# A change to a kernel

A Trainium2 kernel in Tile. Each change is traced through the code before it is run; then its result is given, and at the end why.

## The inputs

From the reference program:

~~~python
D_MODEL = 1024
BATCH = 1
SEQ = 256
DEPTH = 2
DEC_BATCH = 8
DEC_SEQ = 1
PAST_LEN = 256
PAGE_SIZE = 128
HEAD_DIM = D_MODEL // 16
HEADS_PER_GROUP = 4
ATTN_GROUPS = ((128, 1), (512, 4), (2048, 16))
N_GROUPS = len(ATTN_GROUPS)
N_HEADS = N_GROUPS * HEADS_PER_GROUP
ATTN_WIDTH = N_HEADS * HEAD_DIM
POOL_WINDOWS = (2, 4, 8, 16)
POOL_WIDTH = D_MODEL // 4
POOL_GROUP_DIM = POOL_WIDTH // len(POOL_WINDOWS)
POOL_STATE = max(POOL_WINDOWS) - 1
D_FF = ((8 * D_MODEL // 3 + 127) // 128) * 128
N_MOD = 9
IN_WIDTH = 3 * ATTN_WIDTH + POOL_WIDTH + 2 * D_MODEL
EPS = 1e-6
kernel_name = "hybrid_dilated_pool_decoder_step"
_drawn_inputs = setup_inputs
def setup_inputs(seed: int = 0) -> dict:
    key = jax.random.key(seed)
    ks = jax.random.split(key, 32)
    f32 = jnp.float32
    def nrm(k, shape, s):
        return jax.random.normal(k, shape, f32) * s
    def cshape(w):
        return (DEPTH, DEC_BATCH, min(w, PAST_LEN), HEADS_PER_GROUP, HEAD_DIM)
    w0, w1, w2 = ATTN_GROUPS[0][0], ATTN_GROUPS[1][0], ATTN_GROUPS[2][0]
    return {
        'x_prompt': nrm(ks[0], (BATCH, SEQ, D_MODEL), 1.0),
        'x_sample': nrm(ks[1], (DEC_BATCH, DEC_SEQ, D_MODEL), 1.0),
        'cache_k_g0': nrm(ks[2], cshape(w0), 1.0),
        'cache_v_g0': nrm(ks[3], cshape(w0), 1.0),
        'cache_k_g1': nrm(ks[4], cshape(w1), 1.0),
        'cache_v_g1': nrm(ks[5], cshape(w1), 1.0),
        'cache_k_g2': nrm(ks[6], cshape(w2), 1.0),
        'cache_v_g2': nrm(ks[7], cshape(w2), 1.0),
        'state_pool': nrm(ks[8], (DEPTH, DEC_BATCH, POOL_STATE, POOL_WIDTH), 1.0),
        'c_prompt': nrm(ks[9], (BATCH, D_MODEL), 1.0),
        'c_sample': nrm(ks[10], (DEC_BATCH, D_MODEL), 1.0),
        'w_ada': nrm(ks[11], (DEPTH, D_MODEL, N_MOD * D_MODEL), 0.5 * D_MODEL ** -0.5),
        'b_ada': nrm(ks[12], (DEPTH, N_MOD * D_MODEL), 0.02),
        'norm_g': 1.0 + nrm(ks[13], (DEPTH, 3, D_MODEL), 0.02),
        'ffn_w1': nrm(ks[14], (DEPTH, 2, D_MODEL, 2 * D_FF), D_MODEL ** -0.5),
        'ffn_w2': nrm(ks[15], (DEPTH, 2, D_FF, D_MODEL), D_FF ** -0.5),
        'w_in': nrm(ks[16], (DEPTH, D_MODEL, IN_WIDTH), D_MODEL ** -0.5),
        'q_norm_g': 1.0 + nrm(ks[17], (DEPTH, HEAD_DIM), 0.02),
        'k_norm_g': 1.0 + nrm(ks[18], (DEPTH, HEAD_DIM), 0.02),
        'w_oa': nrm(ks[19], (DEPTH, ATTN_WIDTH, D_MODEL), ATTN_WIDTH ** -0.5),
        'pool_w': nrm(ks[20], (DEPTH, len(POOL_WINDOWS), POOL_GROUP_DIM, POOL_GROUP_DIM), POOL_GROUP_DIM ** -0.5),
        'pool_scale': 1.0 + nrm(ks[21], (DEPTH, POOL_WIDTH), 0.02),
        'w_op': nrm(ks[22], (DEPTH, POOL_WIDTH, D_MODEL), POOL_WIDTH ** -0.5),
        'w_out': nrm(ks[23], (DEPTH, D_MODEL, D_MODEL), D_MODEL ** -0.5),
    }
def setup_inputs(seed=0):
    import zlib
    import numpy as np
    out = dict(_drawn_inputs(seed))
    spreads = {}
    factors = {'norm_g': 2.829, 'q_norm_g': 48.531, 'k_norm_g': 8.665, 'pool_scale': 8.0}
    for name, (base, spread) in spreads.items():
        noise = np.random.default_rng([zlib.crc32(name.encode()), seed]).standard_normal(out[name].shape)
        drawn = base * np.exp(spread * noise) if base else spread * noise
        out[name] = __import__('jax').numpy.asarray(drawn.astype(out[name].dtype))
    for name, factor in factors.items():
        out[name] = (out[name] * factor).astype(out[name].dtype)
    return out
~~~

## The kernel

This version passes the check below. Parts that the changes do not touch are left out, as marked.

~~~python
import heapq
from contextlib import ExitStack
import concourse.bass as bass
import concourse.tile as tile
from concourse import mybir
from concourse._compat import with_exitstack
F32 = mybir.dt.float32
F32R = mybir.dt.float32r
I32 = mybir.dt.int32
AF = mybir.ActivationFunctionType
OP = mybir.AluOpType
AX = mybir.AxisListType
PSUM = bass.MemoryType.PSUM
P = 128
D = 1024
KC = 8
FF = 2816
FC = 22
NP = 256
NS = 8
NT = NP + NS
DEPTH = 2
EPS = 1e-6
SEGS = ((0, 32), (32, 16), (48, 4))
PIECES = (([(0, 0, 13)], 0, 13), ([(0, 0, 13)], 13, 13), ([(0, 0, 6), (1, 6, 7)], 26, 13),
          ([(1, 0, 9), (2, 9, 4)], 39, 13))
ADA_RUNS = ((18, 6), (0, 6), (8, 6), (8, 6), (0, 6))
ADA_AT = ((2, 4, 6, 7, 9, 10, 12, 13, 15, 16, 18, 19, 21, 22, 24, 25, 27, 28), (),
          (61, 63, 65, 67, 69, 71, 73, 75), (95, 98, 101, 104, 107, 110, 113, 116), ())
# ... lines 30 to 36 stand in the diff
               ("use", 2, 0), ("mm", 1, 1), ("mm", 1, 2), ("norm", 2), ("mm", 2, 0), ("mm", 2, 2),
               ("mm", 2, 1), ("split", 3))
SLOPES = [2.0 ** (-8.0 * h / 12) for h in range(1, 13)]
C_DIST = 0
C_BO = C_DIST + 3 * 256
C_CNT = C_BO + 36
C_I2 = C_CNT + 2 * 16
C_FM = C_I2 + 64
C_G = C_FM + 2
C_PM = C_G + 16
C_BLK = C_PM + 2
C_NEG = C_BLK + 128
# ... lines 49 to 57 left out
R_QG = R_G + DEPTH * 24
R_KG = R_QG + DEPTH
R_PS = R_KG + DEPTH
R_N = R_PS + DEPTH * 2
class Clock:
# ... lines 63 to 66 left out
    def free(self, what):
        while self.free_at.get(what, 0.0) > self.t:
            yield min(self.free_at[what] - self.t, 0.3)
    def hold(self, what, eng=None):
        self.free_at[what] = eng.t + self.LATENCY if eng else 1e9
# ... lines 72 to 74 left out
    def run(self, until):
        while self.tasks and self.tasks[0][0] <= until:
            _, n, gen = heapq.heappop(self.tasks)
# ... lines 78 to 87 left out
class Engine:
    def __init__(self, eng, clock, fixed, each):
        self.eng, self.clock, self.fixed, self.each, self.t = eng, clock, fixed, each, 0.0
# ... lines 91 to 99 left out
    def done(self):
        return max(0.0, self.t - self.clock.t) + Clock.LATENCY
class Weights:
    RAW, HI, LO = 3, 4, 4
    def __init__(self, nc, act, vec, src, extra, raw_pool, hi_pool, lo_pool, on_tile):
        self.nc, self.A, self.V = nc, act, vec
        self.rp, self.hp, self.lp = raw_pool, hi_pool, lo_pool
        self.on_tile, self.bufs = on_tile, self.HI
        self.src, self.slot, self.tiles = [], [], src.shape[0]
# ... lines 109 to 113 left out
        self.raw, self.hi, self.lo = {}, {}, {}
        self.loaded = self.high = self.low = self.seen = 0
    def load_to(self, n):
        while self.loaded < min(n, self.n):
            t = self.rp.tile([P, 16 * 128], F32, name="wraw")
            self.nc.sync.dma_start(t, self.src[self.loaded])
            self.raw[self.loaded] = t
            self.loaded += 1
    def half(self, i):
        return self.raw[self.slot[i // 2]][:, (i % 2) * 1024:(i % 2) * 1024 + 1024]
    def high_to(self, n):
        while self.high < min(n, 2 * self.tiles):
            i = self.high
            self.load_to(self.slot[i // 2] + 1)
            self.hi[i] = self.hp.tile([P, 1024], F32R, name="whi", bufs=self.bufs)
            self.A.copy(self.hi[i], self.half(i))
            self.high += 1
    def low_to(self, n):
        while self.low < min(n, 4 * self.tiles):
            i, c = self.low // 2, self.low % 2 * 512
            self.high_to(i + 1)
            if c == 0:
                self.lo[i] = self.lp.tile([P, 1024], F32R, name="wlo", bufs=self.bufs)
            self.V.tensor_tensor(self.lo[i][:, c:c + 512], self.half(i)[:, c:c + 512],
                                         self.hi[i][:, c:c + 512].bitcast(F32), op=OP.subtract)
# ... lines 139 to 151 left out
def decoder_step_kernel(ctx: ExitStack, tc: tile.TileContext, wts, ada0, ada, xin, first_in, consts_in, sel_in,
# ... lines 153 to 155 left out
    pool = lambda name, bufs, **kw: ctx.enter_context(tc.tile_pool(name=name, bufs=bufs, **kw))
    cst = pool("cst", 1)
# ... lines 158 to 166 left out
    ps_sc = pool("ps_sc", 2, space=PSUM)
    ps_tr = pool("ps_tr", 1, space=PSUM)
    ps_oo = pool("ps_oo", 1, space=PSUM)
    ctx.enter_context(tc.manual_schedule())
    clock = Clock()
    V = Engine(nc.vector, clock, 0.12, 1.04e-3)
    A = Engine(nc.scalar, clock, 0.15, 0.86e-3)
    G = Engine(nc.gpsimd, clock, 0.15, 2.2e-3)
    fc = cst.tile([P, F_N], F32, name="fc")
    nc.scalar.dma_start(fc, first_in)
    par = cst.tile([P, R_N], F32, name="par")
# ... lines 178 to 184 stand in the diff
    sc_t = fc[:, F_C:F_C + KC * 32].rearrange("p (k t) -> p k t", t=32)
    A.activation(sc_t, sc_t, AF.Silu)
    qg8 = cst.tile([P, DEPTH], F32, name="qg8")
    cst1 = ones_d[:, 0:1]
    acc = cst.tile([P, 288], F32, name="acc")
    G.memset(acc[:, NT:288], 1.0)
    mods = [modp.tile([P, 9, KC, 9], F32, name="mods") for _ in range(DEPTH)]
    ada_order = [(l, k, q) for l in range(DEPTH) for k in range(9) for q in range(4)][8:]
    in_stream, in_fill = [], []
    for n, (s_, f_) in enumerate(ADA_RUNS):
        in_stream.append([ada_order.pop(0) for _ in range(s_)])
        in_fill += [ada_order.pop(0) for _ in range(f_)]
# ... lines 197 to 200 left out
    def ada_load(n, pool_, tag, bufs):
        for _ in range(n):
            if in_fill:
                a = in_fill.pop(0)
                t = pool_.tile([P, 2, 4, 256], F32, name="araw", tag=tag, bufs=bufs)
# ... lines 206 to 211 left out
    def ada_use(n, ps_pool, tag):
        done = []
        for _ in range(min(n, len(ada_raw))):
            (l, k, q), t = ada_raw.pop(0)
            pa = ada_acc_tile(q, ps_pool, tag)
            for r in range(2):
                for c in range(4):
                    nc.tensor.matmul(pa[32 * c:32 * c + 32], sc_t[:, 2 * q + r], t[:, r, c],
                                     start=(q + r == 0), stop=(q == 3 and r == 1), tile_position=(0, 32 * c))
            clock.t += 0.93
            if q == 3:
                done.append((l, k, 0, KC, pa))
        return done
    def ada_extra(s_, a):
        ada_raw.insert(0, (a, W.raw.pop(s_).rearrange("p (k c n) -> p k c n", k=2, c=4)))
        done = ada_use(1, ps_ada, "pa")
        yield 1.5
        for d in done:
            ada_finish(*d)
    def ada_steps(l, k, m0, m1, pa):
        n = m1 - m0
        tt = sml.tile([P, KC, 32], F32, name="tt", bufs=1)
        V.transpose(tt[:, 0:n].rearrange("p m t -> p (m t)"), pa)
        yield
        dst = mods[l][:, k, m0:m1]
        b = par[:, R_B + l * 72 + k * 8 + m0:R_B + l * 72 + k * 8 + m1]
        V.tensor_tensor(dst, tt[:, 0:n, 0:9], b.unsqueeze(2).to_broadcast([P, n, 9]), op=OP.add)
        yield
        if k % 3 == 1:
            g = par[:, R_G + l * 24 + (k // 3) * 8 + m0:R_G + l * 24 + (k // 3) * 8 + m1]
            V.scalar_tensor_tensor(dst, dst, 1.0, g.unsqueeze(2).to_broadcast([P, n, 9]),
                                           op0=OP.add, op1=OP.mult)
        elif k % 3 == 2:
            V.tensor_scalar(dst, dst, 0.5, None, op0=OP.mult)
    def ada_finish(*args):
        for _ in ada_steps(*args):
            pass
    class Filler:
        def __init__(self, pool_):
            self.pool, self.n, self.step, self.done = pool_, 0, 0, []
# ... lines 252 to 258 left out
        def use(self):
            self.step += 1
            self.done += ada_use(2, ps_sc, "sc") if self.step < 3 else ada_use(2, ps_ada, "pa")
        def finish(self):
            while self.done:
                ada_finish(*self.done.pop(0))
    now = {}
    copies = []
    for kv in range(2):
        copies.append((og0[kv], cg0[kv]))
        for src, dst in ((cg1, og1), (cg2, og2)):
            for i in range(4):
                copies.append((dst[kv, :, 2 * i:2 * i + 2], src[kv, :, 2 * i:2 * i + 2]))
# ... lines 272 to 274 left out
    def on_tile(t):
        l, u = divmod(t, wts.shape[0] // DEPTH)
        for n, a in enumerate(at_tile.get(t, [])):
# ... lines 278 to 280 left out
        if t == 1:
            nc.sync.dma_start(cc, consts_in)
# ... lines 283 to 289 left out
    W = Weights(nc, A, V, wts, {t + 1: [ada_src(*n) for n in v] for t, v in at_tile.items()}, rawp, hip, lop, on_tile)
    def rsqrt(v, y, t, a, side=iter(())):
        V.tensor_scalar(t, v.bitcast(I32), 1, None, op0=OP.logical_shift_right)
        next(side, None)
        V.tensor_scalar(y.bitcast(I32), t, -1.0, 1595932665.0, op0=OP.mult, op1=OP.add)
        next(side, None)
        V.scalar_tensor_tensor(a, y, -0.703952253, y, op0=OP.mult, op1=OP.mult)
        next(side, None)
        V.tensor_tensor(a, a, v, op=OP.mult)
        next(side, None)
        V.scalar_tensor_tensor(y, a, 0.703952253 * 2.38924456, y, op0=OP.add, op1=OP.mult)
        next(side, None)
        V.tensor_tensor(a, y, y, op=OP.mult)
        next(side, None)
        V.tensor_tensor(a, a, v, op=OP.mult)
        next(side, None)
        V.scalar_tensor_tensor(a, a, -10.0 / 3.0, a, op0=OP.add, op1=OP.mult)
        next(side, None)
        V.scalar_tensor_tensor(y, a, 5.0, y, op0=OP.add, op1=OP.mult)
    def sumsq(m):
        if m == 0:
            A.activation(acc[:, 0:NT], x[:, 0], AF.Square)
            return
        sq = sml.tile([P, NT], F32, name="sq", bufs=4)
        A.activation(sq, x[:, m], AF.Square)
        yield 0.0 if m == KC - 1 else A.done()
        V.scalar_tensor_tensor(acc[:, 0:NT], acc[:, 0:NT], EPS * D / P if m == KC - 1 else 0.0, sq,
                                       op0=OP.add, op1=OP.add)
    def rms(side=iter(())):
        ps = ps_oo.tile([P, 288], F32, name="oo")
        nc.tensor.matmul(ps, ones_d, acc, start=True, stop=True)
        vt = sml.tile([P, 9, 32], F32, name="vt", bufs=1)
        next(side, None)
        V.transpose(vt.rearrange("p b r -> p (b r)"), ps)
        return vt
    def rms_rows(vt, side=iter(())):
        y = sml.tile([P, 9], F32, name="ny")
        rsqrt(vt[:, :, 0], y, sml.tile([P, 9], I32, name="nt"), sml.tile([P, 9], F32, name="na"), side)
        rb = sml.tile([P, 9, 32], F32, name="rb", bufs=1)
        rb = rb.rearrange("p b r -> p (b r)")
        V.transpose(rb, y.unsqueeze(2).to_broadcast([P, 9, 32]))
        return rb
    def h_samples(l, i, m0, m1):
        md = mods[l]
        n = m1 - m0
        hs = sml.tile([P, KC, NS], F32, name="hs")[:, 0:n]
        sh = md[:, 3 * i, m0:m1, 1:9]
        V.tensor_tensor(hs, x[:, m0:m1, NP:NT], md[:, 3 * i + 1, m0:m1, 1:9], op=OP.mult)
        rb, hi, lo = yield
        h, lw = hi[:, m0:m1, NP:NT], lo[:, m0:m1, NP:NT]
        V.tensor_tensor(hs, hs, rb[:, NP:NT].unsqueeze(1).to_broadcast([P, n, NS]), op=OP.mult)
        yield
        V.tensor_tensor(h, hs, sh, op=OP.add)
        yield
        V.tensor_tensor(hs, hs, sh, op=OP.add)
        V.tensor_tensor(lw, hs, h.bitcast(F32), op=OP.subtract)
    def h_scale(l, i, m, rb, t):
        V.scalar_tensor_tensor(t, x[:, m, 0:NP], mods[l][:, 3 * i + 1, m, 0:1], rb[:, 0:NP],
                                       op0=OP.mult, op1=OP.mult)
    def h_shift(l, i, m, hi, t):
        A.activation(hi[:, m, 0:NP], t, AF.Identity, bias=mods[l][:, 3 * i, m, 0:1])
    def h_low(l, i, m, hi, lo, t):
        V.scalar_tensor_tensor(lo[:, m, 0:NP], t, mods[l][:, 3 * i, m, 0:1],
                                       hi[:, m, 0:NP].bitcast(F32), op0=OP.add, op1=OP.subtract)
    def new_h():
        return hp.tile([P, KC, NT], F32R, name="h_hi"), hp.tile([P, KC, NT], F32R, name="h_lo")
    def norm_mod(l, i, pool_, fill):
        fill.use()
        smp = h_samples(l, i, 0, KC)
        def before():
            if fill.done and fill.done[0][1] == 3 * i + 1:
                yield from ada_steps(*fill.done.pop(0))
# ... lines 362 to 364 left out
        vt = rms(side)
        fill.use()
        fill.use()
        rb = rms_rows(vt, side)
# ... lines 369 to 371 left out
        for m in range(KC):
            ts.append(pool_.tile([P, NP], F32, name="ht", tag="ft", bufs=8))
# ... lines 374 to 377 left out
            if m in ON_POOL:
                G.tensor_tensor(ts[m], ts[m], mods[l][:, 3 * i, m, 0:1].to_broadcast([P, NP]), op=OP.add)
                G.tensor_tensor(lo[:, m, 0:NP], ts[m], hi[:, m, 0:NP].bitcast(F32), op=OP.subtract)
# ... lines 381 to 390 left out
    def mm(ps, b, ops):
        n = len(ops)
        for k, (ah, al) in enumerate(ops):
# ... lines 394 to 397 left out
    def mm_late(chunks, ops):
        n = len(ops)
        held = []
        for k, (ah, al) in enumerate(ops):
            for ps, b in chunks:
                held.append((k in ON_POOL, k, ps, block(ps, b + k, ah, k == 0), al))
        held.sort(key=lambda v: v[:2])
        for _, k, ps, wh, al in held:
# ... lines 406 to 408 left out
    def act_table(f):
        t = sml.tile([P, 1], F32, name="tab")
        A.activation(t, cst1, f)
    def acc_tile():
        return ps_mm.tile([P, NT], F32, name="mm")
    def residual(l, k, m, ps):
        g = mods[l][:, k, m]
        t = sml.tile([P, NS], F32, name="rs")
        V.scalar_tensor_tensor(x[:, m, 0:NP], ps[:, 0:NP], g[:, 0:1], x[:, m, 0:NP],
                                       op0=OP.mult, op1=OP.add)
        V.tensor_tensor(t, ps[:, NP:NT], g[:, 1:9], op=OP.mult)
        V.tensor_tensor(x[:, m, NP:NT], x[:, m, NP:NT], t, op=OP.add)
# ... lines 421 to 423 left out
    def ffn(l, i, b, h, nxt):
        hh, hl = h
        with tc.tile_pool(name="ffn", bufs=1) as fp:
# ... lines 427 to 435 left out
            def gated(c, pg, pu, s, a):
                A.activation(s, pg, AF.Silu)
                V.tensor_tensor(a, s, pu, op=OP.mult)
                yield V.done()
                A.copy(ah[:, c], a)
                G.tensor_tensor(al[:, c], a, ah[:, c].bitcast(F32), op=OP.subtract)
            for c in range(FC):
# ... lines 443 to 453 left out
                s = fp.tile([P, NT], F32, name="fsi", tag="ft", bufs=8)
                a = fp.tile([P, NT], F32, name="fa", tag="ft", bufs=8)
# ... lines 456 to 467 left out
    def mixer(l, b, h):
        hh, hl = h
        mp = ctx.enter_context(ExitStack())
        mp_ = mp.enter_context(tc.tile_pool(name="mix", bufs=1))
        ax = ExitStack()
        at = ax.enter_context(tc.tile_pool(name="att", bufs=1))
# ... lines 474 to 476 left out
        oh = mp_.tile([P, 6, NT], F32R, name="oh")
        ol = mp_.tile([P, 6, NT], F32R, name="ol")
        ph = mp_.tile([P, 2, NT], F32R, name="ph")
        pl = mp_.tile([P, 2, NT], F32R, name="pl")
        rows = at.tile([P, 14, NT], F32, name="rows")
        qn = tg[:, 10:16]
        n16 = 16 + NP
        sqkv = at.tile([P, 9, 64], F32, name="sqkv")
        yq = at.tile([P, NT], F32, name="yq", tag="z")
        def kv_load(src, i):
            _, s0, n = PIECES[i]
            t = at.tile([P, n * 64], F32, name="kv", bufs=2)
            nc.sync.dma_start(t, src[l, :, s0 * 64:(s0 + n) * 64])
            return t
        def qk_chunk(j, ps, ss):
            dst = qn[:, j] if j < 6 else rows[:, j - 6]
            g = qg8[:, l:l + 1] if j < 6 else par[:, R_KG + l:R_KG + l + 1]
            sq = sml.tile([P, NT], F32, name="sq", bufs=4)
            A.activation(sq, ps, AF.Square)
            A.activation(dst, ps, AF.Copy, scale=g)
            st["sq"].append(sq)
            if j % 4 < 3:
                return
            yield A.done()
            i = j // 4
            for c in range(4):
                nc.tensor.matmul(ss[32 * c:32 * c + 32], cc[:, C_BO + 4 - 2 * i:C_BO + 36 - 2 * i], st["sq"].pop(0),
                                 start=(i == 0), stop=(i == 2), tile_position=(0, 32 * c))
            clock.t += 0.5
            if j == 11:
                clock.spawn(qk_norm(ss))
        def qk_norm(ss):
            v = at.tile([P, NT], F32, name="vq", tag="s", bufs=4)
            V.tensor_scalar(v, ss, EPS, None, op0=OP.add)
            t = at.tile([P, NT], I32, name="tq", tag="s", bufs=4)
            rsqrt(v, yq, t, t.bitcast(F32))
            yh, ys = [at.tile([P, NT], F32R, name="yr", tag="s", bufs=4) for _ in range(2)]
# ... lines 514 to 544 stand in the diff
                z = at.tile([P, 3, 4, 2, NS, 2], F32, name="z", tag="z")
                for e in range(2):
                    fm = cc[:, C_FM + e:C_FM + e + 1]
                    for q in range(2):
                        V.tensor_scalar(z[:, :, :, q, :, e],
                                                src[:, c0 + q:c0 + 6:2, NP:NT].unsqueeze(2).to_broadcast([P, 3, 4, NS]),
                                                fm, None, op0=OP.mult)
                yield V.done()
                yield from clock.free("tr")
                pz = ps_tr.tile([P, 3, 64], F32, name="tr")
                for i in range(3):
                    nc.tensor.matmul(pz[:, i], z[:, i].rearrange("p s a b c -> p (s a b c)"),
                                     cc[:, C_I2:C_I2 + 64], start=True, stop=True)
                clock.t += 0.65
                V.tensor_copy(sqkv[:, t:t + 3], pz)
                clock.hold("tr", V)
            s55 = at.tile([P, 55], F32, name="s55")
            for i, (gs, s0, n) in enumerate(PIECES):
                yield from kv_wait()
                kk = kv.pop(0)[0].rearrange("p (s d) -> p s d", d=64)
                for g, a0, n_ in gs:
                    G.tensor_tensor(kk[:, a0:a0 + n_], kk[:, a0:a0 + n_],
                                            sqkv[:, g].unsqueeze(1).to_broadcast([P, n_, 64]), op=OP.mult)
                yield G.done()
                V.tensor_reduce(s55[:, s0:s0 + n], kk, axis=AX.X, op=OP.add)
                clock.spawn(kv_next(), V.done())
            sp = at.tile([P, 3, 64], F32, name="sp")
            V.tensor_tensor(sp, sqkv[:, 3:6], sqkv[:, 0:3], op=OP.mult)
            V.tensor_reduce(s55[:, 52:55], sp, axis=AX.X, op=OP.add)
            V.tensor_tensor(s55, s55, cc[:, C_SB:C_SB + 55], op=OP.add)
            m1 = at.tile([P, 1], F32, name="m1")
            V.tensor_reduce(m1, s55, axis=AX.X, op=OP.max)
            yield V.done()
            yield from clock.free("tr")
            pt = ps_tr.tile([P, P], F32, name="tr")
            nc.tensor.transpose(pt, m1.to_broadcast([P, P]), ident)
            mb = at.tile([P, P], F32, name="mb")
            V.tensor_tensor(mb, pt, cc[:, C_NEG:C_NEG + 128], op=OP.add)
            nm = at.tile([P, 1], F32, name="nm")
            V.tensor_reduce(nm, mb, axis=AX.X, op=OP.max, negate=True)
            clock.hold("tr", V)
            yield V.done()
            p55 = at.tile([P, 55], F32, name="p55")
            l1 = at.tile([P, 1], F32, name="l1")
            A.activation(p55, s55, AF.Exp, bias=nm, accum_out=l1)
            yield A.done()
            yield from clock.free("tr")
            pt = ps_tr.tile([P, 1], F32, name="tr")
            nc.tensor.matmul(pt, cc[:, C_BLK:C_BLK + 128], l1, start=True, stop=True)
            rl = at.tile([P, 1], F32, name="rl")
            V.reciprocal(rl, pt)
            clock.hold("tr", V)
            V.tensor_scalar(p55, p55, rl, None, op0=OP.mult)
            os = at.tile([P, 3, 64], F32, name="os", tag="sp")
            o2 = at.tile([P, 64], F32, name="o2")
            for g in range(3):
                V.tensor_scalar(os[:, g], sqkv[:, 6 + g], p55[:, 52 + g:53 + g], None, op0=OP.mult)
            yield V.done()
            for i, (gs, s0, n) in enumerate(PIECES):
                yield from kv_wait()
                vv = kv.pop(0)[0].rearrange("p (d s) -> p d s", s=n)
                for g, a0, n_ in gs:
                    w = vv[:, :, a0:a0 + n_]
                    G.tensor_tensor(w, w, p55[:, s0 + a0:s0 + a0 + n_].unsqueeze(1).to_broadcast([P, 64, n_]),
                                            op=OP.mult)
                yield G.done()
                for g, a0, n_ in gs:
                    V.tensor_reduce(o2, vv[:, :, a0:a0 + n_], axis=AX.X, op=OP.add)
                    V.tensor_tensor(os[:, g], os[:, g], o2, op=OP.add)
                clock.spawn(kv_next(), V.done())
            zo = at.tile([P, 3, 2, 64], F32, name="zo", tag="z")
            for e in range(2):
                V.tensor_scalar(zo[:, :, e], os, cc[:, C_PM + e:C_PM + e + 1], None, op0=OP.mult)
            yield V.done()
            yield from clock.free("tr")
            po = ps_tr.tile([P, 6, NS], F32, name="tr")
            for g in range(3):
                nc.tensor.matmul(po[:, 2 * g:2 * g + 2].rearrange("p a b -> p (a b)"),
                                 zo[:, g].rearrange("p a b -> p (a b)"),
                                 cc[:, C_G:C_G + 16], start=True, stop=True)
            A.copy(oh[:, :, NP:NT], po)
            clock.hold("tr")
            yield A.done()
            V.tensor_tensor(ol[:, :, NP:NT], po, oh[:, :, NP:NT].bitcast(F32), op=OP.subtract)
            clock.hold("tr", V)
        def prompt(t, hp_):
            nk = t + 1
            u = 2 * t + hp_
            while st["scored"] < u or st["ended"] < u - 1:
# ... lines 634 to 652 stand in the diff
            l1 = at.tile([P, 2], F32, name="pl1", bufs=2)
            rl = at.tile([P, 2], F32, name="prl", bufs=2)
            for e in range(2):
                V.tensor_reduce(nm[:, e:e + 1], s[e], axis=AX.XY, op=OP.max, negate=True)
            yield V.done()
            for e in range(2):
# ... lines 659 to 668 stand in the diff
                    yield from clock.free("tr")
# ... lines 670 to 682 stand in the diff
                        h_ = 4 * g + 2 * hp_ + e
# ... lines 684 to 697 stand in the diff
            sb = at.tile([P, 2, 16 + NP], F32, name="sb")
            n = n16
            gp = G
            u = rows[:, 12:14]
            us = u[:, :, NP:NT]
            for i, w in enumerate((2, 4, 8, 16)):
                r = 64 * (i % 2)
                V.tensor_reduce(sm[r:r + 64, i // 2], st["state"][r:r + 64, i // 2, :, 16 - w:15],
                                        axis=AX.X, op=OP.add)
            gp.memset(sa[:, :, 0:16], 0.0)
            gp.memset(sb[:, :, 0:16], 0.0)
            gp.tensor_copy(sa[:, :, 16:17], u[:, :, 0:1])
            gp.tensor_tensor(sa[:, :, 17:n], u[:, :, 1:NP], u[:, :, 0:NP - 1], op=OP.add)
            gp.tensor_tensor(sb[:, :, 16:n], sa[:, :, 16:n], sa[:, :, 14:n - 2], op=OP.add)
            gp.tensor_tensor(sa[:, 1, 16:n], sb[:, 1, 16:n], sb[:, 1, 12:n - 4], op=OP.add)
            gp.tensor_tensor(sb[64:, 1, 16:n], sa[64:, 1, 16:n], sa[64:, 1, 8:n - 8], op=OP.add)
            for c in range(2):
                for r, src in ((0, sa), (64, sb)):
                    cnt = cc[r:r + 64, C_CNT + c * 16:C_CNT + c * 16 + 16]
                    gp.tensor_tensor(sa[r:r + 64, c, 16:32], src[r:r + 64, c, 16:32], cnt, op=OP.mult)
                    gp.tensor_scalar(sa[r:r + 64, c, 32:n], src[r:r + 64, c, 32:n],
                                     cc[r:r + 64, C_IW + c:C_IW + c + 1], None, op0=OP.mult)
            gp.tensor_tensor(sa[:, :, 16:n], sa[:, :, 16:n], u[:, :, 0:NP], op=OP.subtract)
            yield G.done()
            V.tensor_tensor(sm, sm, us, op=OP.add)
# ... lines 723 to 740 stand in the diff
                clock.spawn(sample())
                for i in range(4):
                    clock.spawn(prompt(i // 2, i % 2))
        st = {"scored": 0, "ended": 0, "sq": []}
        kv = []
        def kv_next():
            n = st["kvn"]
            st["kvn"] += 1
            if n < 2 * len(PIECES):
                kv.append((kv_load(ksamp if n < len(PIECES) else vsamp, n % len(PIECES)), clock.t + 6.0))
            yield
# ... lines 752 to 754 left out
        st["kvn"] = 0
        st["state"] = at.tile([P, 2, NS, 15], F32, name="state")
        nc.gpsimd.dma_start(st["state"], state[l])
        st["pw"] = at.tile([P, 2, P], F32, name="pw")
        nc.gpsimd.dma_start(st["pw"], poolw_in[l])
        ss = ps_oo.tile([P, NT], F32, name="oo")
        two = [acc_tile(), acc_tile()]
        b = mm_late([(two[0], b), (two[1], b + KC)], hops)
        for j in range(36):
# ... lines 764 to 770 left out
            if j == 26:
                while not st.get("qk"):
                    clock.tick(0.2)
                nc.sync.dma_start(rows_out[l], rows)
# ... lines 775 to 779 left out
            elif j < 20:
                A.copy(rows[:, j - 6], ps)
                if j == 17:
                    st["v"] = True
# ... lines 784 to 786 left out
            else:
                while j == 30 and st["scored"] < 4:
                    clock.tick(0.2)
                A.activation(tg[:, j - 20], ps, AF.Tanh, scale=0.5)
        clock.drain()
        ax.close()
        with tc.tile_pool(name="out", bufs=1) as op_:
            fill.pool = op_
            mh, ml = new_h()
            def merged(m):
                G.tensor_tensor(tg[:, m], tg[:, m], tg[:, 8 + m], op=OP.add)
                yield G.done()
                A.copy(mh[:, m], tg[:, m])
                yield A.done()
                G.tensor_tensor(ml[:, m], tg[:, m], mh[:, m].bitcast(F32), op=OP.subtract)
            for m in range(KC):
                pa = acc_tile()
                b = mm(pa, b, [(oh[:, k], ol[:, k]) for k in range(6)])
                pp = acc_tile()
                b = mm(pp, b, [(ph[:, k], pl[:, k]) for k in range(2)])
                V.scalar_tensor_tensor(tg[:, m], tg[:, m], 1.0, pa, op0=OP.add, op1=OP.mult)
                V.scalar_tensor_tensor(tg[:, 8 + m], tg[:, 8 + m], 1.0, pp, op0=OP.add, op1=OP.mult)
                clock.spawn(merged(m), V.done())
# ... lines 810 to 825 left out
    if ne > 1:
        early.append((acc_tile(), ps_tr.tile([P, NT], F32, name="tr")))
    if ne > 2:
        early.append(tuple(ps_sc.tile([P, NT], F32, name="sc") for _ in range(2)))
    with tc.tile_pool(name="start", bufs=1) as sp:
        first = {}
        def first_load(j):
            m0, m1 = FIRST[j]
            for k in (1, 0):
                n = KC * 128 * (m1 - m0)
                t = sp.tile([P, n], F32, name="a0", tag=f"a{n}",
                            bufs=2 * sum(m1 - m0 == b - a for a, b in FIRST))
# ... lines 838 to 840 left out
        def first_use(j, k):
# ... lines 842 to 844 left out
            for r in range(KC):
                for c in range(4):
                    nc.tensor.matmul(pa[32 * c:32 * c + 32], sc_t[:, r], t[:, r, c],
                                     start=(r == 0), stop=(r == KC - 1), tile_position=(0, 32 * c))
            ada_finish(0, k, m0, m1, pa)
        def first_norm(j):
# ... lines 851 to 855 left out
            ts = [sp.tile([P, NP], F32, name="ht", bufs=4) for m in range(m0, m1)]
# ... lines 857 to 869 left out
        def first_split(t):
# ... lines 871 to 875 left out
            W.hp, W.lp, W.bufs = sp, sp, 2
            for n in (5, 6):
                W.high_to(n)
                W.low_to(2 * n)
            W.hp, W.lp, W.bufs = *pools, W.HI
        def warm(n):
            if n:
                pw = ps_oo.tile([P, P], F32, name="oo")
                for _ in range(n):
                    nc.tensor.matmul(pw, ones_d, ones_d, start=True, stop=True)
        nc.sync.dma_start(x, xin)
        for op, j in FIRST_LOADS:
            if op == "a":
# ... lines 889 to 907 stand in the diff
        b, h = mixer(l, b, h)
        b, h = ffn(l, 2, b, h, (l + 1, 0) if l + 1 < DEPTH else None)
        if l + 1 == DEPTH:
            for o, i in copies:
                nc.sync.dma_start(o, i)
# ... lines 913 to 919 stand in the diff
        diff = (128 + p)[:, None] - np.arange(256)[None, :]
        ok = (diff >= 0) & (diff <= win) & (diff % dil == 0)
        c[:, C_DIST + g * 256:C_DIST + g * 256 + 256] = np.where(ok, diff, big)
# ... lines 923 to 931 stand in the diff
            cnt = np.minimum(w, np.arange(16) + 1)
            o = C_CNT + k * 16
            c[64 * half:64 * half + 64, o:o + 16] = (np.float32(1) / cnt.astype(np.float32))[None]
            c[64 * half:64 * half + 64, C_IW + k] = 1.0 / w
    c[p, C_I2 + p % 64] = 1
    c[p, C_FM + p // 64] = 1
    r = p % 32
    c[p, C_G + (r // 16) * 8 + (r % 16) // 2] = 1
    c[p, C_PM + p % 2] = 1
    same = (p[:, None] % 32) == (p[None, :] % 32)
    c[:, C_BLK:C_BLK + 128] = same
    c[:, C_NEG:C_NEG + 128] = np.where(same, 0, -big)
    seg, hh = p // 32, 2 * (r // 16) + p % 2
    sl = np.array(SLOPES, np.float32)
    for g, (s0, n) in enumerate(SEGS):
        dil, rows = (1, 4, 16)[g], (128, 256, 256)[g]
        row = dil * (seg[:, None] * n + np.arange(n)[None, :])
        c[:, C_SB + s0:C_SB + s0 + n] = -sl[4 * g + hh][:, None] * (rows - row)
        c[:, C_SB + 52 + g] = np.where(seg == 0, 0, -big)
    return c, sel
def _first(call):
    import numpy as np
    f = np.zeros((P, F_N), np.float32)
    f[:, F_ID:F_ID + 128] = np.eye(P)
    ct = np.zeros((P, KC, 32), np.float32)
# ... lines 957 to 959 left out
def _sample_rows(caches, l):
    import numpy as np
    out = []
    for g, (s0, n) in enumerate(SEGS):
# ... lines 964 to 966 left out
    return np.concatenate(out, axis=1)
def kernel(**inputs):
    import numpy as np
    import concourse.bacc as _bacc
    import concourse.tile as _tile
    from concourse import mybir as _mybir
    from concourse.bass_utils import run_bass_kernel_spmd as _run
    a = {k: np.asarray(v) for k, v in inputs.items()}
# ... lines 975 to 982 left out
    for l in range(DEPTH):
        for f in range(2):
            w1 = a["ffn_w1"][l, f].reshape(KC, P, 2, FC, P).transpose(3, 2, 0, 1, 4)
            w2 = blocks(a["ffn_w2"][l, f], (2, 0, 1, 3))
            if f == 1:
                stream.append(tiles(blocks(a["w_in"][l], (2, 0, 1, 3))))
                both = np.concatenate([a["w_oa"][l], a["w_op"][l]], axis=0)
# ... lines 990 to 993 left out
    wts = np.concatenate(stream, axis=0)
    wa = a["w_ada"].reshape(DEPTH, KC, P, 9, 8, 4, 32)
    ada = wa.reshape(DEPTH, 4, 2, P, 9, 8, 4, 32).transpose(0, 4, 1, 3, 2, 6, 5, 7).reshape(DEPTH * 36, P, 2048)
    ada0 = np.concatenate([wa[0, :, :, k, m0:m1].transpose(1, 0, 3, 2, 4).reshape(P, -1)
                           for m0, m1 in FIRST for k in (1, 0)], axis=1)
    ada = ada[8:]
    xall = np.concatenate([a["x_prompt"][0], a["x_sample"][:, 0]], axis=0)
    xin = xall.T.reshape(KC, P, NT).transpose(1, 0, 2)
    par = np.zeros((P, R_N), np.float32)
    par[:, R_B:R_G] = a["b_ada"].reshape(DEPTH * 72, P).T
    par[:, R_G:R_QG] = a["norm_g"].reshape(DEPTH * 24, P).T
    par[:, R_QG:R_KG] = np.tile(a["q_norm_g"], (1, 2)).T
    par[:, R_KG:R_PS] = np.tile(a["k_norm_g"], (1, 2)).T
    par[:, R_PS:] = a["pool_scale"].reshape(DEPTH * 2, P).T
    poolw = np.zeros((DEPTH, P, 2, P), np.float32)
# ... lines 1009 to 1012 left out
    call = np.concatenate([a["c_prompt"], a["c_sample"]], axis=0)
    ck = [a[f"cache_k_g{g}"] for g in range(3)]
    cv = [a[f"cache_v_g{g}"] for g in range(3)]
    ksamp = np.stack([_sample_rows(ck, l).reshape(P, -1) for l in range(DEPTH)])
    vsamp = np.stack([np.concatenate([_sample_rows(cv, l)[:, s0:s0 + n].transpose(0, 2, 1).reshape(P, -1)
                                      for _, s0, n in PIECES], axis=1) for l in range(DEPTH)])
    state = a["state_pool"].transpose(0, 3, 1, 2).reshape(DEPTH, 2, P, NS, 15).transpose(0, 2, 1, 3, 4)
    lb = DEPTH * NS
    moved = {
        "cg0": np.stack([c[0][:, :, 1:].reshape(lb, 4, 8128) for c in (ck, cv)]),
        "cg1": np.stack([c[1].reshape(lb, 8, 8192) for c in (ck, cv)]),
        "cg2": np.stack([c[2].reshape(lb, 8, 8192) for c in (ck, cv)]),
        "cpool": a["state_pool"][:, :, 1:].reshape(lb, 14 * 256),
    }
    consts, sel = _constants()
    ins = {"wts": wts, "ada0": ada0, "ada": ada, "x": xin, "first": _first(call), "consts": consts, "sel": sel,
           "params": par, "poolw": poolw, "ksamp": ksamp, "vsamp": vsamp, "state": state, **moved}
# ... lines 1030 to 1036 stand in the diff
        v = np.ascontiguousarray(v)
        arrays[f"in_{name}_dram"] = v
        args.append(nc.dram_tensor(f"in_{name}_dram", v.shape, f32, kind="ExternalInput").ap())
    for name, shape in outs.items():
        args.append(nc.dram_tensor(f"out_{name}_dram", shape, f32, kind="ExternalOutput").ap())
    with _tile.TileContext(nc) as tc:
        decoder_step_kernel(tc, *args)
    r = _run(nc, [arrays], core_ids=[0])
    got = {name: np.asarray(r.results[0][f"out_{name}_dram"]) for name in outs}
    y = got["y"].transpose(1, 0, 2).reshape(D, NT).T
    y_p, y_s = y[:NP].reshape(1, NP, D), y[NP:].reshape(NS, 1, D)
    rows = got["rows"].transpose(0, 2, 1, 3).reshape(DEPTH, 14 * P, NT).transpose(0, 2, 1)
    kv = [rows[:, :, :768].reshape(DEPTH, NT, 3, 4, 64), rows[:, :, 768:1536].reshape(DEPTH, NT, 3, 4, 64)]
    u = rows[:, :, 1536:]
    prompt, sample = [], []
    for g in range(3):
        keep = (128, 256, 256)[g]
        for i in range(2):
# ... lines 1055 to 1057 left out
            sample.append(np.concatenate([old, new], axis=2))
    pool_p = u[:, None, NP - 15:NP]
    pool_s = np.concatenate([got["opool"].reshape(DEPTH, NS, 14, 256), u[:, NP:][:, :, None]], axis=2)
    out = [y_p, y_s, *prompt, pool_p, *sample, pool_s]
    return tuple(np.ascontiguousarray(o) for o in out)
~~~

## The check

Each version is built for the chip and then run in the instruction-level simulator with its race detector on. The run must end, and the outputs must be finite and agree with the reference within bounds. A version can fail by a data race, a semaphore race, a deadlock, NaN or inf, wrong values, a read of memory that it has not written, or a refusal by the build. The simulator fills memory that was never written with NaN and refuses most reads of bytes that still belong to an earlier tile. Tile gives a tile its slot at its first write; tiles of one tag take their slots in the order in which the code first writes them, while other ready work may be reordered; a deadlock over slots is found when the kernel is built. The race detector takes semaphore waits and drains, with what follows from them, as order. Queue order serves between TensorE's matmuls and transposes, except in the row-tile case below; on another engine it does not order a compute instruction's write after an earlier compute instruction's read, whatever the distance. It also counts as data races, when nothing orders them, two engines on one PSUM bank and 32-partition quadrant, reads included; two matmuls from different row tiles of one tiling mode into one bank and quadrant; and two Pool instructions in which different Q7 cores both read or both write the same 16 partitions, the cores being counted from each operand's start partition. A wait on an engine's compute instruction covers its earlier compute instructions. Most reads of SBUF or PSUM bytes last written under another tensor's name are refused, padding included.

## Change 1, to the kernel above

~~~diff
--- before.py
+++ after.py
@@ -30,7 +30,7 @@
 ON_POOL = (1, 3, 5)
 FIRST = ((0, 4), (4, 6), (6, 8))
 FIRST_LOADS = (("a", 0), ("w", 0), ("a", 1), ("w", 1), ("w", 2), ("a", 2), ("w", 3))
-WARM = 35
+WARM = ((512, 14), (264, 10), (256, 10), (128, 10), (384, 8), (512, 6))
 FIRST_ORDER = (("warm", 8), ("use", 0, 1), ("use", 0, 0), ("warm", 12), ("norm", 0), ("use", 1, 1),
                ("split", 0), ("warm", 3), ("use", 1, 0), ("warm", 1), ("norm", 1), ("mm", 0, 0), ("split", 1),
                ("warm", 3), ("split", 2), ("mm", 1, 0), ("mm", 0, 1), ("use", 2, 1), ("mm", 0, 2),
@@ -178,7 +178,8 @@
     nc.scalar.dma_start(par, params_in)
     x = cst.tile([P, KC, NT], F32, name="x")
     cc = cst.tile([P, C_N], F32, name="cc")
-    hs = cst.tile([P, 3, P], F32R, name="hs")
+    hs = cst.tile([P, 12, P], F32R, name="hs")
+    nc.gpsimd.dma_start(hs, sel_in)
     ident = fc[:, F_ID:F_ID + 128]
     ones_d = cst.tile([P, P], F32, name="ones_d")
     G.memset(ones_d, 1.0 / D)
@@ -514,31 +515,29 @@
             V.tensor_copy(yh, yq)
             V.scalar_tensor_tensor(ys, yh.bitcast(F32), cc[:, C_LM:C_LM + 1], yq, op0=OP.mult, op1=OP.add)
             yield V.done()
-            for i in range(3):
-                for c0 in (0, 2):
-                    yield from clock.free("sc")
-                    pb = [ps_sc.tile([P, NT], F32, name="sc") for _ in range(2)]
-                    for e in range(2):
-                        r = 32 * (c0 + e)
-                        nc.tensor.matmul(pb[e], hs[r:r + 32, i], ys[r:r + 32],
-                                         start=True, stop=True, tile_position=(r, 0))
-                    clock.t += 0.25
-                    for e in range(2):
-                        j = 4 * i + c0 + e
-                        dst = qn[:, j] if j < 6 else rows[:, j - 6]
-                        V.tensor_tensor(dst, dst, pb[e], op=OP.mult)
-                    clock.hold("sc", V)
+            for j0 in range(0, 12, 2):
+                yield from clock.free("sc")
+                pb = [ps_sc.tile([P, NT], F32, name="sc") for _ in range(2)]
+                for e in range(2):
+                    nc.tensor.matmul(pb[e], hs[:, j0 + e], ys, start=True, stop=True)
+                clock.t += 0.25
+                for e in range(2):
+                    j = j0 + e
+                    dst = qn[:, j] if j < 6 else rows[:, j - 6]
+                    V.tensor_tensor(dst, dst, pb[e], op=OP.mult)
+                clock.hold("sc", V)
             st["qk"] = True
             start()
         def v_rows():
             vt = st["vt"] = at.tile([P, 2, 768], F32, name="vt")
-            for c in range(6):
+            for c in range(0, 6, 2):
                 yield from clock.free("tr")
-                pt = ps_tr.tile([P, 2, 128], F32, name="tr")
+                pt = ps_tr.tile([P, 2, 2, 128], F32, name="tr")
                 for t in range(2):
-                    nc.tensor.transpose(pt[:, t], rows[:, 6 + c, t * 128:t * 128 + 128], ident)
-                clock.t += 0.43
-                A.copy(vt[:, :, c * 128:c * 128 + 128], pt)
+                    for e in range(2):
+                        nc.tensor.transpose(pt[:, t, e], rows[:, 6 + c + e, t * 128:t * 128 + 128], ident)
+                clock.t += 0.65
+                A.copy(vt[:, :, c * 128:c * 128 + 256].rearrange("p t (e d) -> p t e d", e=2), pt)
                 clock.hold("tr", A)
         def sample():
             for src, c0, t in ((qn, 0, 0), (rows, 0, 3), (rows, 6, 6)):
@@ -634,19 +633,21 @@
                 yield 0.4
             q0 = t * 128
             s = [at.tile([P, 3, nk * 128], F32, name="s", bufs=4) for _ in range(2)]
-            for g in range(3):
-                c = 2 * g + hp_
-                d0 = C_DIST + g * 256 + (0 if t else 128)
+            for gs in ((0, 1, 2),) if t == 0 else ((0, 1), (2,)):
                 yield from clock.free("sc")
-                sc = [ps_sc.tile([P, nk * 128], F32, name="sc") for _ in range(2)]
-                for e in range(2):
-                    r = 64 * e
-                    nc.tensor.matmul(sc[e], qn[r:r + 64, c, q0:q0 + 128], rows[r:r + 64, c, 0:nk * 128],
-                                     start=True, stop=True, tile_position=(r, 0))
-                clock.t += 0.44 * nk
-                for e in range(2):
-                    V.scalar_tensor_tensor(s[e][:, g], cc[:, d0:d0 + nk * 128], -SLOPES[2 * c + e], sc[e],
-                                                   op0=OP.mult, op1=OP.add)
+                sc = [ps_sc.tile([P, len(gs), nk * 128], F32, name="sc") for _ in range(2)]
+                for i, g in enumerate(gs):
+                    c = 2 * g + hp_
+                    for e in range(2):
+                        r = 64 * e
+                        nc.tensor.matmul(sc[e][:, i], qn[r:r + 64, c, q0:q0 + 128], rows[r:r + 64, c, 0:nk * 128],
+                                         start=True, stop=True, tile_position=(r, 0))
+                clock.t += 0.22 * nk * len(gs) + 0.25
+                for i, g in enumerate(gs):
+                    d0 = C_DIST + g * 256 + (0 if t else 128)
+                    for e in range(2):
+                        V.scalar_tensor_tensor(s[e][:, g], cc[:, d0:d0 + nk * 128], -SLOPES[4 * g + 2 * hp_ + e],
+                                                       sc[e][:, i], op0=OP.mult, op1=OP.add)
                 clock.hold("sc", V)
             st["scored"] += 1
             nm = at.tile([P, 2], F32, name="pnm", bufs=2)
@@ -659,10 +660,6 @@
                 A.activation(s[e], s[e], AF.Exp, bias=nm[:, e:e + 1], accum_out=l1[:, e:e + 1])
             yield A.done()
             V.reciprocal(rl, l1)
-            dg = [at.tile([P, P], F32, name="dg", bufs=4) for _ in range(2)]
-            for e in range(2):
-                V.tensor_scalar(dg[e], ident, rl[:, e:e + 1], None, op0=OP.mult)
-            yield V.done()
             for e in range(2):
                 sf = s[e].rearrange("p g k -> p (g k)")
                 for q in range(nk):
@@ -670,13 +667,13 @@
                     pt = ps_tr.tile([P, 3, 128], F32, name="tr")
                     for i in range(3):
                         k0 = (3 * q + i) * 128
-                        nc.tensor.matmul(pt[:, i], sf[:, k0:k0 + 128], dg[e], start=True, stop=True)
-                    clock.t += 0.64
+                        nc.tensor.transpose(pt[:, i], sf[:, k0:k0 + 128], ident)
+                    clock.t += 0.45
                     A.copy(sf[:, 384 * q:384 * q + 384], pt.rearrange("p a b -> p (a b)"))
                     clock.hold("tr", A)
             yield A.done()
             yield from clock.free("oo")
-            po = ps_oo.tile([P, 3, 128], F32, name="oo")
+            po = ps_oo.tile([P, 4, 128], F32, name="oo")
             for g in range(3):
                 for kt in range(nk):
                     for e in range(2):
@@ -684,14 +681,22 @@
                         nc.tensor.matmul(po[64 * e:64 * e + 64, g], st["vt"][:, kt, h_ * 64:h_ * 64 + 64],
                                          s[e][:, g, kt * 128:kt * 128 + 128], start=(kt == 0), stop=(kt == nk - 1),
                                          tile_position=(0, 64 * e))
-            clock.t += 0.75 * nk
+            for e in range(2):
+                nc.tensor.matmul(po[64 * e:64 * e + 64, 3], rl[:, e:e + 1].to_broadcast([P, 64]), ident,
+                                 start=True, stop=True, tile_position=(0, 64 * e))
+            clock.t += 0.66 * nk + 0.45
             st["ended"] += 1
-            dh = oh[:, hp_:6:2, q0:q0 + 128]
-            A.copy(dh, po)
+            of = at.tile([P, 4, 128], F32, name="of", bufs=2)
+            A.copy(of[:, 3], po[:, 3])
             clock.hold("oo")
             yield A.done()
-            V.tensor_tensor(ol[:, hp_:6:2, q0:q0 + 128], po, dh.bitcast(F32), op=OP.subtract)
+            V.tensor_tensor(of[:, 0:3], po[:, 0:3], of[:, 3].unsqueeze(1).to_broadcast([P, 3, 128]), op=OP.mult)
             clock.hold("oo", V)
+            yield V.done()
+            dh = oh[:, hp_:6:2, q0:q0 + 128]
+            A.copy(dh, of[:, 0:3])
+            yield A.done()
+            V.tensor_tensor(ol[:, hp_:6:2, q0:q0 + 128], of[:, 0:3], dh.bitcast(F32), op=OP.subtract)
         def pooling():
             sm = at.tile([P, 2, NS], F32, name="sm")
             sa = at.tile([P, 2, 16 + NT], F32, name="sa")
@@ -723,18 +728,20 @@
             V.tensor_tensor(sm, sm, cc[:, C_IW:C_IW + 2].unsqueeze(2).to_broadcast([P, 2, NS]), op=OP.mult)
             V.tensor_tensor(sa[:, :, n:n + NS], sm, us, op=OP.subtract)
             yield V.done()
+            yield from clock.free("sc")
+            pp = [ps_sc.tile([P, NT], F32, name="sc") for _ in range(2)]
             for c in range(2):
-                yield from clock.free("sc")
-                pp = ps_sc.tile([P, NT], F32, name="sc")
-                nc.tensor.matmul(pp, st["pw"][:, c], sa[:, c, 16:], start=True, stop=True)
-                clock.t += 0.44
-                psc = par[:, R_PS + l * 2 + c:R_PS + l * 2 + c + 1]
-                A.activation(ph[:, c], pp, AF.Copy, scale=psc)
-                clock.hold("sc")
-                yield A.done()
-                V.scalar_tensor_tensor(pl[:, c], pp, psc, ph[:, c].bitcast(F32),
+                nc.tensor.matmul(pp[c], st["pw"][:, c], sa[:, c, 16:], start=True, stop=True)
+            clock.t += 0.9
+            clock.hold("sc")
+            psc = [par[:, R_PS + l * 2 + c:R_PS + l * 2 + c + 1] for c in range(2)]
+            for c in range(2):
+                A.activation(ph[:, c], pp[c], AF.Copy, scale=psc[c])
+            yield A.done()
+            for c in range(2):
+                V.scalar_tensor_tensor(pl[:, c], pp[c], psc[c], ph[:, c].bitcast(F32),
                                                op0=OP.mult, op1=OP.subtract)
-                clock.hold("sc", V)
+            clock.hold("sc", V)
         def start():
             if st.get("qk") and st.get("v"):
                 clock.spawn(v_rows())
@@ -889,19 +896,21 @@
                 first_load(j)
             else:
                 W.load_to(j + 1)
-        raw = sp.tile([P, 3, P], F32, name="sel")
-        nc.scalar.dma_start(raw, sel_in)
         for m in range(KC):
             for _ in sumsq(m):
                 pass
-        warm(WARM)
+        wr = sp.tile([P, 512], F32R, name="wr")
+        G.memset(wr.bitcast(F32), 1.0)
+        for n, c in WARM:
+            pw = ps_oo.tile([P, n], F32, name="oo")
+            for _ in range(c):
+                nc.tensor.matmul(pw, wr[:, 0:P], wr[:, 0:n], start=True, stop=True)
         vt = rms()
         rb = rms_rows(vt)
         V.tensor_scalar(par[:, R_G:R_PS], par[:, R_G:R_PS], 0.375, None, op0=OP.mult)
         V.tensor_scalar(qg8, par[:, R_QG:R_QG + DEPTH], 0.125, None, op0=OP.mult)
         for op, *a in FIRST_ORDER:
             {"warm": warm, "use": first_use, "norm": first_norm, "split": first_split, "mm": first_products}[op](*a)
-        A.copy(hs, raw)
     b, h = early, (hi, lo)
     for l in range(DEPTH):
         b, h = ffn(l, 0, b, h, (l, 1))
@@ -913,7 +922,7 @@
 def _constants():
     import numpy as np
     c = np.zeros((P, C_N), np.float32)
-    sel = np.zeros((P, 3, P), np.float32)
+    sel = np.zeros((P, 12, P), np.float32)
     p = np.arange(P)
     big = np.float32(1e30)
     for g, (win, dil) in enumerate(((128, 1), (512, 4), (2048, 16))):
@@ -923,9 +932,9 @@
     c[p, C_BO + 4 + p // 64] = 1.0 / 64
     c[p, C_BO + 20 + p // 64] = 1.0 / 64
     c[p % 32 >= 16, C_LM] = -1
-    for i in range(3):
+    for j in range(12):
         for e in range(2):
-            sel[p % 16 == 2 * i + e, i, e * 64:e * 64 + 64] = 1
+            sel[(p // 32 == j % 4) & (p % 16 == 2 * (j // 4) + e), j, e * 64:e * 64 + 64] = 1
     for k in range(2):
         for half in range(2):
             w = 2 ** (2 * k + half + 1)
@@ -1030,7 +1039,7 @@
     outs = {"y": (P, KC, NT), "rows": (DEPTH, P, 14, NT),
             "og0": moved["cg0"].shape, "og1": moved["cg1"].shape, "og2": moved["cg2"].shape,
             "opool": moved["cpool"].shape}
-    nc = _bacc.Bacc("TRN2", target_bir_lowering=False, num_devices=1)
+    nc = _bacc.Bacc("TRN2", target_bir_lowering=False, num_devices=1, dynamic_dma_scratch_size=8192)
     f32 = _mybir.dt.float32
     arrays, args = {}, []
     for name, v in ins.items():
~~~

### Trace

1. The hunks, in order.
- `WARM` becomes (width, count) pairs.
- `hs` grows to `[P, 12, P]` F32R and is loaded by `nc.gpsimd.dma_start(hs, sel_in)`.
- `qk_norm`: full 128-row matmuls on `hs[:, j0 + e]`, tag `sc`.
- `v_rows`: `pt` becomes `[P, 2, 2, 128]`, tag `tr`.
- `prompt` scores: several groups per `sc` tile.
- `dg` is removed; PE transposes replace the `dg` matmuls; `po` becomes `[P, 4, 128]`, tag `oo`.
- Two broadcast matmuls of `rl` into `po[:, 3]`; new tile `of`; `oh` and `ol` come from `of`.
- `pooling`: two `sc` tiles at once.
- Start: `raw` and `A.copy(hs, raw)` removed; new `wr`; new warm-up loop.
- `sel` has 12 planes.
- `dynamic_dma_scratch_size=8192`.

2. The load of `hs`. The source is declared f32 and the destination is F32R. The Trainium skill ("DMA: Bandwidth & Descriptors") states that a float32r destination always casts and that a cast needs the GpSimd queue; the line uses `nc.gpsimd`. The DMA writes all 12 × 128 columns under the name `hs`, as F32R, and the first reader is the matmul in `qk_norm`, a read after a write that Tile tracks. The transfer is 128 partitions × 1536 elements, 6144 B a partition, contiguous on both sides. Does it fit an 8192 B descriptor scratch? One run a partition means a few hundred 16-byte descriptors; the Trainium skill does not say how a smaller scratch limits a casting DMA. This stays a small risk.

3. The selector. Old: chunk j = 4i + c used rows 32c..32c+31 of `hs[:, i]`, with ones where p % 16 == 2i + e. New: plane j has ones where p // 32 == j % 4 and p % 16 == 2(j // 4) + e. For j = 0: rows 0, 16 feed columns 0..63, rows 1, 17 feed columns 64..127. For j = 6: c = 2, i = 1, rows 66, 82 and 67, 83. For j = 11: c = 3, i = 2, rows 100, 116 and 101, 117. These are the old rows. The contraction now covers all of `ys` against zeros: could 0 × inf arise? `ss` is written on all four quadrants with 32 rows each, so `v = ss + EPS` is at least 1e-6 and `rsqrt` gives finite values on every partition; `ys` is fully written by the `scalar_tensor_tensor`. Closed. `dst` follows j as before.

4. `v_rows`. `pt` is 512 fp32, exactly one 2 KiB bank. c = 0: `rows[:, 6]`, `rows[:, 7]` to `vt` columns 0..255; c = 2: rows 8, 9 to 256..511; c = 4: rows 10, 11 to 512..767. The view `p t (e d) -> p t e d` matches `pt[:, t, e]`. All 768 columns are covered, and nothing accumulates in the bank.

5. Scores. t = 0: tile `[P, 3, 128]`, 1536 B. t = 1: `[P, 2, 256]`, 2048 B, then `[P, 1, 256]`. Each fits a bank, so `ps_sc` keeps two banks. Do different row tiles meet in one bank? e = 0 (row 0) always writes `sc[0]`, e = 1 (row 64) always `sc[1]`, two live tiles. The order is (g0, e0), (g0, e1), (g1, e0), and so on, so one bank sees one row tile per allocation. On slot reuse, the new first write waits for the VectorE reads of the old tile, which waited for its matmuls. Every matmul has `start=True, stop=True` on its own columns; the clear of bits leaves data intact. The slope index: 2c + e = 2(2g + hp_) + e = 4g + 2hp_ + e, the new expression. Each `scalar_tensor_tensor` has one PSUM input. Both tiles are written before any read and are freed by VectorE alone, so two slots suffice.

6. Normalisation moved. Old: `sf.T @ diag(rl)` scaled each query column. New: plain transposes, fp32 in and out, give `sf[k, q]` unnormalised. In place: q = 0 reads blocks 0..2 and overwrites columns 0..383; q = 1 handles 384..767. With `dg` gone, so are its VectorE ops and `yield V.done()`; the transposes depend on the Exp write of `s[e]`, which remains a tracked dependency.

7. The `rl` matmul. out[m, n] = sum over k of rl[k, e] × ident[k, n] = rl[n, e], on partitions 64e..64e+63 of `po[:, 3]`. Head e's output sits on the same partitions with query n on the free axis, so the factor lines up. The accumulation groups: for each g, kt = 0 has `start`, kt = nk − 1 closes, and e = 0, 1 use different quadrants. The `rl` matmuls come after g = 2 closes; the Trainium skill ("TensorE: Matmul & The Clock Gate") states that matmuls start and end in program order, so their clear hits no open group. `po` is 2048 B, one bank. The stationary operand has step 0 over 64 columns; `m1.to_broadcast([P, P])` in `sample` shows a stride-0 TensorE operand building, though not provably in this role. `rl` has `bufs=2` and now lives until these matmuls. `prompt` u begins scoring only at `st["ended"] >= u - 1`, so u + 2 writes `rl` after u has traced its matmuls. No slot cycle forms.

8. `of`. ScalarE writes `of[:, 3]` from the bank, then VectorE reads `po[:, 0:3]` and `of[:, 3]`. Two engines on one bank? The VectorE op reads `of[:, 3]`, so it waits for the ScalarE copy to complete. It writes `of[:, 0:3]`, disjoint from column block 3, before `A.copy(dh, ...)` reads it. One PSUM input, one SBUF input. `oh` is rounded by the copy, `ol` is the difference, as before. The unnormalised sums are bounded, as each exp term is at most 1. `of` of u + 2 is written well after the last ops of u are traced, since u has only short yields left.

9. `pooling`. Both matmuls, then both ScalarE reads, then both VectorE reads. VectorE on `pp[c]` reads `ph[:, c]`, which orders it after ScalarE on that bank. `clock.hold("sc")` is set before the `yield`, so no other task traces an `sc` write in between.

10. Warm-up. `G.memset(wr.bitcast(F32), 1.0)` writes all 512 columns under the name `wr` before the matmuls. Widths are at most 512, one bank; six tiles pass in turn through the single `oo` slot, TensorE only, then `rms` takes it. The doubt: an F32R matmul operand produced through an F32 view. Every other F32R operand in the printed code is written as F32R. 1.0 is exact in any rounding, so values are no concern, and `pw` is never read. Whether the build refuses such a producer, the Trainium skill does not say. This is the main open risk.

11. SBUF. `hs` +4608 B; `of` +4096; `dg` −2048; scratch, by the parameter's name, frees 8192 of 16384. Net in the mixer: 6656 − 8192 = −1536 B. In the start pool: `wr` +2048, `raw` −1536, with `hs`: 5120 − 8192 < 0. Space does not tighten.

12. Weighing. The index arithmetic, bank use and slot use close on printed lines. No fault is certain. The possible ones, in order: a build refusal of `wr` or of the broadcast stationary operand, then the smaller scratch with the casting DMA. The riskiest new access is VectorE reading `po` next to the ScalarE copy; its operand `of[:, 3]` closes it. The version is expected to pass.

Verdict before the run: it passes the check (chance of passing: 66 in 100).

### Result

The version passed the check. It also gave the right result on a Trainium2 chip.

## Why change 1 passed

A near version deadlocked:

~~~text
DeadlockException: Deadlock detected!
Tile of_4104 (needed by I-4105, InstTensorCopy from kernel.py::98) is waiting for a slot of tag 'of' (without tag= or offset=, a tile's tag is its name) of pool 'att' (bufs=1); all of that tag's slots are held by of_4029.
Tile kv_4213 (needed by I-4214, InstDMACopy from kernel.py::490) is waiting for a slot of tag 'kv' (without tag= or offset=, a tile's tag is its name) of pool 'att' (bufs=2); all of that tag's slots are held by kv_3308, kv_4154.
If the tiles on a line above must be live at the same time, raise bufs= for their tag or give some of them another tag.
  line 1046, in kernel: with _tile.TileContext(nc) as tc:
~~~

From that version to this one:

~~~diff
--- before.py
+++ after.py
@@ -31,5 +31,5 @@
 FIRST = ((0, 4), (4, 6), (6, 8))
 FIRST_LOADS = (("a", 0), ("w", 0), ("a", 1), ("w", 1), ("w", 2), ("a", 2), ("w", 3))
-WARM = 35
+WARM = ((512, 14), (264, 10), (256, 10), (128, 10), (384, 8), (512, 6))
 FIRST_ORDER = (("warm", 8), ("use", 0, 1), ("use", 0, 0), ("warm", 12), ("norm", 0), ("use", 1, 1),
                ("split", 0), ("warm", 3), ("use", 1, 0), ("warm", 1), ("norm", 1), ("mm", 0, 0), ("split", 1),
@@ -687,5 +687,5 @@
             clock.t += 0.66 * nk + 0.45
             st["ended"] += 1
-            of = at.tile([P, 4, 128], F32, name="of")
+            of = at.tile([P, 4, 128], F32, name="of", bufs=2)
             A.copy(of[:, 3], po[:, 3])
             clock.hold("oo")
@@ -900,5 +900,10 @@
             for _ in sumsq(m):
                 pass
-        warm(WARM)
+        wr = sp.tile([P, 512], F32R, name="wr")
+        G.memset(wr.bitcast(F32), 1.0)
+        for n, c in WARM:
+            pw = ps_oo.tile([P, n], F32, name="oo")
+            for _ in range(c):
+                nc.tensor.matmul(pw, wr[:, 0:P], wr[:, 0:n], start=True, stop=True)
         vt = rms()
         rb = rms_rows(vt)
~~~

The tightest place is the new tile `of`. `prompt` u frees `oo` at `clock.hold("oo", V)`, but still has two reads of `of` to trace: `A.copy(dh, of[:, 0:3])` and the VectorE op writing `ol`. Prompt u + 1 can then trace its matmuls and `A.copy(of[:, 3], po[:, 3])` with no yield between, so two `of` tiles are live. `bufs=2` gives the second one a slot.

The rule comes from the message: tiles of one tag that are live together each need a slot. With one slot, `of_4104` (I-4105, the first write) waits for `of_4029`. The message names no reader. Likely a remaining read of `of_4029` stood behind the blocked copy on ScalarE, or on VectorE behind an op that needs that copy. This assumes `tc.manual_schedule()` keeps trace order. Tile found the cycle while building, so no program existed.

The `kv_4213` line is likely a consequence. `kv` has `bufs=2` in both versions, and its slots are freed by VectorE reduces in `sample`, which proceed once VectorE is not stalled behind `of`.

A third `of` tile is far off: u + 2 starts scoring only at `st["ended"] >= u + 1`, and must pass scores, Exp and transposes while u has three yields left.

The trace in hindsight. Step 8 decided it, but incompletely: it tests u + 2 against u and never says that u + 1 overlaps u and needs the second slot of `of`. Step 12 accordingly names the `po` bank as the riskiest access. Step 8's "well after" rests on left-out `Clock` lines. Step 2's descriptor count and step 11's freed 8192 B were guesses, the latter from a parameter's name. The pass and the correct chip result settle three open doubts for this kernel: `wr` written through an F32 view, the broadcast `rl` as stationary operand, and the casting DMA with the smaller scratch.

To carry over. When a change adds a tile to interleaved tasks and its last reads are traced after the gate that admits the next task, count how many tiles of that tag can be live and compare that count with `bufs`.
